# A change to a kernel

A Trainium2 kernel in raw Bass. Each change is traced through the code before it is run; then its result is given, and at the end why.

## The inputs

From the reference program:

~~~python
D_MODEL = 2048
BATCH = 1
SEQ = 256
DEPTH = 1
HEAD_DIM = 128
MIX_WIDTH = D_MODEL
A_HEADS = MIX_WIDTH // (2 * HEAD_DIM)
B_HEADS = MIX_WIDTH // (2 * HEAD_DIM)
A_WIDTH = A_HEADS * HEAD_DIM
B_WIDTH = B_HEADS * HEAD_DIM
DIFF_DIM = HEAD_DIM // 2
IN_WIDTH = 3 * A_WIDTH + 3 * B_WIDTH
DILATED_CONFIGS = ((128, 1), (512, 4), (2048, 16))
ROPE_THETA = 500000.0
ROPE_FRACTION = 4
D_FF = ((-(-8 * D_MODEL // 3) + 255) // 256) * 256
Q_BLOCK = 128
RMS_EPS = 1e-6
SUBLN_EPS = 1e-5
NEG_INF = -1e30
RET_HEADS = 4
RET_HEAD_DIM = 256
RET_WIDTH = RET_HEADS * RET_HEAD_DIM
RET_CHUNK = 128
RET_ROPE_THETA = 10000.0
MOBA_HEADS = 8
MOBA_HEAD_DIM = 128
MOBA_WIDTH = MOBA_HEADS * MOBA_HEAD_DIM
MOBA_BLOCK = 256
MOBA_TOPK = 3
MOBA_Q_CHUNK = 64
ROT_DIM = MOBA_HEAD_DIM // 4
D_FF_2 = 5632
CONV_WIDTH = 3
EPS = 1e-6
IN_SIZES = (RET_WIDTH, RET_WIDTH, RET_WIDTH, RET_WIDTH,
            MOBA_WIDTH, MOBA_WIDTH, MOBA_WIDTH,
            D_MODEL, D_MODEL)
def setup_inputs(seed=0):
    out = dict(first_inputs(seed))
    for name, value in second_inputs(seed + 1).items():
        if name != "x":
            out[name + "_2"] = value
    return out
def setup_inputs(seed=0):
    import zlib
    import numpy as np
    out = dict(_drawn_inputs(seed))
    spreads = {}
    factors = {'lambda_qk': 8.0,
     'subln': 3.861,
     'norm_ffn': 3.301,
     'ret_norm_w_2': 3.313,
     'conv_b_2': 8.0}
    for name, (base, spread) in spreads.items():
        noise = np.random.default_rng([zlib.crc32(name.encode()), seed]).standard_normal(out[name].shape)
        drawn = base * np.exp(spread * noise) if base else spread * noise
        out[name] = __import__('jax').numpy.asarray(drawn.astype(out[name].dtype))
    for name, factor in factors.items():
        out[name] = (out[name] * factor).astype(out[name].dtype)
    return out
~~~

## The kernel

This version passes the check below. Parts that the changes do not touch are left out, as marked.

~~~python
from collections import namedtuple
from contextlib import ExitStack
import numpy as np
import concourse.bass as bass
from concourse import mybir
from concourse.alu_op_type import AluOpType as ALU
F32 = mybir.dt.float32
F32R = mybir.dt.float32r
ACT = mybir.ActivationFunctionType
AX_X = mybir.AxisListType.X
P = 128
S = 256
TOK = S // P
D = 2048
KD = D // P
N = 512
C = 4
Q = D // N
FF = 5632
NF = FF // N
HD = 128
RD = 256
RING = 4
# ... lines 24 to 28 left out
GR_COL, GM_COL = 7168, 9216
# ... lines 30 to 37 stand in the diff
ORDER_LAST2 = "P1 G2 P5 G3 U2 P6 U3 P3 P7 P2 P4 D0 D1 D2 D3".split()
ORDER_PAIR = "P1 G2 P5 U2 P3 P6 U3 P7 G3 P2 P4".split()
ORDER_PAIR_P3 = "P1 P3 P5 G2 P6 G3 P7 U2 U3 P2 P4".split()
T_FORMS = {"P5": ("B11", "B12"), "P6": ("B11", "B22"), "P7": ("B12", "B22"), "P4": ("B11", "B21"),
           "E5": ("G2", "U2"), "E46": ("G2", "U2"), "E73": ("U2", "U2")}
RAW_FORMS = {"P1": "B11", "P3": "B22", "P2": "B21", "E1": "G2"}
# ... lines 44 to 50 stand in the diff
P5_FIRST = (("round", 2), ("round", 5))
def pair_order(stage):
# ... lines 53 to 70 stand in the diff
    return [f"{c}{j}" for c in letters for j in range(n)]
# ... lines 72 to 83 left out
    stages += [(("down", i), tiles_of("D")) for i in range(1, 4)]
# ... lines 85 to 87 left out
                [((f"ffn{which}", NF), tiles_of("D"))])
# ... lines 89 to 91 left out
PROGRAM = program()
STAGE_T, STEP = {}, {}
STEPS = 0
for stage_, names_ in PROGRAM:
    STAGE_T[stage_] = STEPS
    for name_ in names_:
        STEP[stage_, name_] = STEPS
# ... lines 99 to 102 left out
FFN1_T, FFN1_DOWN_T = STAGE_T["ffn1", 0], STAGE_T["ffn1", NF]
FFN2_T, FFN2_DOWN_T = STAGE_T["ffn2", 0], STAGE_T["ffn2", NF]
Unit = namedtuple("Unit", "b_group a_group bank")
UNITS = {("round", r): Unit(2, 3, 2) if KIND[r] == "R" else Unit(0, 1, 1) for r in UNIT_ROUNDS}
UNITS.update({("merge", n): Unit(0, 1, 2 if n else 1) for n in UNIT_MERGES})
def complete(order):
    parts = {"zeta": ("P3", "E73", "U2", "U3", "P6", "E46"), "epsilon": ("P5", "E5", "U2", "U3", "P7", "E73"),
             "beta": ("E1", "G2", "G3", "P2"), "gamma": ("E46", "G2", "G3", "P4", "P7", "E73")}
    done = {}
    for block, names in parts.items():
# ... lines 113 to 121 stand in the diff
    return stage[0] if stage[0] in ("ffn1", "ffn2") else "rounds2"
# ... lines 123 to 142 left out
    steps = {0: early(1, 7),
             1: [DOWN_T[0] + k for k in range(4)] + [STEP[("round", 2), f"v{k}"] for k in range(3)],
             2: early(3, 9),
             3: [ROUND_T[3] + 10 + k for k in range(9)],
             6: early(7, 7),
             7: [STEP[("round", 7), "v3"]] + [STEP[("merge", 0), name] for name in ("P1", "G2", "P5", "U2", "P6", "U3")]}
    steps[4] = [ROUND_T[5] + 1 + k for k in range(6)]
    steps[5] = [STEP[("round", 5), name] for name in ("U3", "G3", "P4")] + early(6, 3)
# ... lines 151 to 157 left out
Y_SLOTS = 2
# ... lines 159 to 163 left out
Step = namedtuple("Step", "slot count")
Sum = namedtuple("Sum", "count slot other other_count made name after")
def plan_weights():
    loads, steps, sums, more_free = [], [], {}, {}
    free = [-1] * RAW_SLOTS
    freed_by_sum = [None] * RAW_SLOTS
    count = [0] * RAW_SLOTS
    for slot in range(RING):
        count[slot] = -1
    def load(weight, row, col, release, slots=RING, last_sum=None):
        slot = min(range(slots), key=lambda k: free[k])
        loads.append(Load(weight, row, col, slot, free[slot], freed_by_sum[slot]))
        free[slot] = release
        freed_by_sum[slot] = last_sum
        count[slot] += 1
        return Step(slot, 16 * count[slot])
# ... lines 180 to 188 left out
    def with_products(order, a_weight, a_col, b_weight, b_col, down_weight=None, down_row=0, slots=RING):
        b = len(steps)
        at = {name: b + k for k, name in enumerate(order)}
        where = {"B11": (a_weight, 0, a_col), "B12": (b_weight, 0, b_col),
                 "B21": (a_weight, N, a_col), "B22": (b_weight, N, b_col),
                 "G2": (a_weight, 2 * N, a_col), "G3": (a_weight, 3 * N, a_col),
                 "U2": (b_weight, 2 * N, b_col), "U3": (b_weight, 3 * N, b_col)}
        where.update({f"D{n}": (down_weight, down_row, n * N) for n in range(Q)})
        made = {name: at[name] - (2 if name in two_ahead(order) else 1) for name in T_FORMS if name in at}
        release = {"B11": at["P4"], "B12": at["P7"], "B22": max(at["P3"], made["P6"], made["P7"]),
                   "B21": max(at["P2"], made["P4"])}
        if "E1" in at:
            release.update({"G2": at["E46"], "U2": at["E73"]})
        here = {}
        def need(name):
            if name not in here:
                last_sum = at["P7"] if name == "B22" and release[name] == made["P7"] and slots == RING else None
                here[name] = load(*where[name], release.get(name, at.get(name)), slots, last_sum)
            return here[name]
        for name in order:
            if name in T_FORMS:
                mine, other = need(T_FORMS[name][0]), need(T_FORMS[name][1])
                after = at.get({"E5": "E1", "E46": "E5"}.get(name))
                sums[at[name]] = Sum(0, mine.slot, other.slot, other.count, made[name], name, after)
# ... lines 213 to 225 stand in the diff
        cols = [c + r % 2 * N for c in QKV_COL[KIND[r]]]
# ... lines 227 to 257 left out
    count = 0
    for t in sorted(sums, key=lambda t: (sums[t].made, t)):
        count += 2 if sums[t].name == "E46" else 1
        sums[t] = sums[t]._replace(count=count)
    return loads, steps, sums, more_free
def plan_pairs():
    count = [0, 0]
    pairs = {}
    def group(key, pair):
        pairs[key] = pair, count[pair]
        count[pair] += 1
    def alternate(keys, first=0):
        for k, key in enumerate(keys):
            group(key, (first + k) % 2)
    def ffn(which, first):
# ... lines 273 to 281 stand in the diff
        alternate([(f"ffn{which}_down", NF - 1, n) for n in range(Q)], first)
    def unit(stage, first):
# ... lines 284 to 289 left out
        if stage not in UNITS:
# ... lines 291 to 296 left out
        last = unit(stage, first)
        group((*stage, 2), 1 - last)
        return 1 - last
    last = 1
    for r in range(4):
        last = next_pair(("round", r), 1 - last)
# ... lines 303 to 306 left out
        last = next_pair(("round", r), 1 - last)
    for n in range(Q):
        first = 1 - last
# ... lines 310 to 322 left out
    used = [0] * 4
    before = {}
    def piece(key, banks):
        before[key] = {b: used[b] for b in banks}
# ... lines 327 to 378 left out
        for which in ("ab" if i == 0 else "ba"):
# ... lines 380 to 382 left out
def build(nc, ins, out):
    ctx = ExitStack()
    base = DMA_SCRATCH + 128
    def place(name, shape, dtype, at):
        return nc.alloc_sbuf_tensor_at(name, shape, dtype, offset=at)
    KB = 1024
    raw = place("w_raw", [P, RING, C, N], F32, base)
# ... lines 390 to 392 left out
    xt_hi = place("xt_hi", [P, KD, S], F32R, base + 112 * KB)
    xt_lo = place("xt_lo", [P, KD, S], F32R, base + 128 * KB)
    ph = base + 144 * KB
# ... lines 396 to 414 left out
    ht_hi = place("ht_hi", [P, C, S], F32R, ph)
    ht_lo = place("ht_lo", [P, C, S], F32R, ph + 4 * KB)
    ht_last_hi = place("ht_last_hi", [P, C, S], F32R, ph + 16 * KB)
    ht_last_lo = place("ht_last_lo", [P, C, S], F32R, ph + 20 * KB)
    gate = place("gate", [P, TOK, N], F32, ph + 8 * KB)
# ... lines 420 to 426 stand in the diff
    wide_lo = place("wide_lo", [P, 4, 2, P], F32R, ph + 63 * KB)
    a_sum_wide = place("a_sum_wide", [P, C, S], F32, ph)
    wide_sum = place("wide_sum", [P, 4, 2, P], F32, ph + 4 * KB)
    staged = [place(f"staged{k}", [P, TOK, N], F32, ph + (67 + 4 * k) * KB) for k in range(2)]
# ... lines 431 to 455 left out
    h2_hi = place("h2_hi", [P, C, S], F32R, ph)
    h2_lo = place("h2_lo", [P, C, S], F32R, ph + 4 * KB)
# ... lines 458 to 465 left out
    at = ph + 75 * KB
# ... lines 467 to 480 left out
    rstd = small("rstd", 6, TOK)
# ... lines 482 to 495 left out
    acc = ctx.enter_context(nc.psum_tensor("acc", [P, 2, TOK, N], F32))
    misc = ctx.enter_context(nc.psum_tensor("misc", [P, 4, N], F32))
    def sem(name):
        return ctx.enter_context(nc.semaphore(name))
    raw_ready = [sem(f"raw_ready{i}") for i in range(RAW_SLOTS)]
    hi_ready = sem("hi_ready")
    lo_ready = sem("lo_ready")
    first_hi_ready = sem("first_hi_ready")
    first_lo_ready = sem("first_lo_ready")
    tile_used = sem("tile_used")
    pair_read = [sem("pair0_read"), sem("pair1_read")]
    drained = [sem(f"misc{b}_drained") for b in range(4)]
# ... lines 508 to 548 left out
    hid_turned = sem("hid_turned")
# ... lines 550 to 556 left out
    conv_done = [sem("conv_a_done"), sem("conv_b_done")]
# ... lines 558 to 562 left out
    hid_ready = sem("hid_ready")
    sum_ready = sem("weight_sum_ready")
    s_sum_ready = sem("s_sum_ready")
    s_hi_done = sem("s_hi_done")
    s_lo_done = sem("s_lo_done")
    wide_sum_ready = sem("wide_sum_ready")
    wide_hi_done = sem("wide_hi_done")
    wide_lo_done = sem("wide_lo_done")
    staged_added = [sem("staged0_added"), sem("staged1_added")]
    p1_copied = sem("p1_copied")
# ... lines 573 to 579 stand in the diff
    lam_sums_ready = sem("lam_sums_ready")
    lam_exp_done = sem("lam_exp_done")
    before = plan_misc_banks()
# ... lines 583 to 589 stand in the diff
        pair, count = pairs[key]
        eng.wait_ge(pair_read[pair], count + 1)
    def bank_read(eng, key, b):
        eng.wait_ge(drained[b], before[key][b] + 1)
    def nth(stage):
        return SUM_STAGES.index(stage) + 1
# ... lines 596 to 646 left out
        for tok in range(TOK):
# ... lines 648 to 653 left out
    def _(pool):
        def load(dst, src, signal):
            pool.dma_start(dst, src).then_inc(signal, 16)
        pool.wait_ge(tile_used, 1)
# ... lines 658 to 660 left out
        load(ident[:, :], ins["ident"], ident_loaded)
        pool.wait_ge(tile_used, 5)
# ... lines 663 to 676 stand in the diff
        for i in range(1, NF):
            if i == NF - 1:
                pool.wait_ge(tile_used, STEP[("ffn2", i), "P4"] + 1)
                load(final_row[:], ins["final_norm_w_2"].partition_broadcast(P), row_loaded)
            for n in range(Q):
                group_read(pool, ("ffn2_down", i - 1, n))
                k = n % 2
                pool.dma_start(x[:, :, n * N:(n + 1) * N], staged[k][:], accum_op=ALU.add).then_inc(staged_added[k], 16)
    @block.tensor
    def _(pe):
        def products(t, parts, first=True, last=True, shared=False, between=None, signal=tile_used):
# ... lines 688 to 726 left out
        def both(banks, a_hi, a_lo):
            return [(bank, a_hi[:, :, tok * P:(tok + 1) * P], a_lo[:, :, tok * P:(tok + 1) * P])
                    for tok, bank in enumerate(banks)]
        def pair_banks(pair):
            return [acc[:, pair, tok, :] for tok in range(TOK)]
        def pair_free(key):
            pair, count = pairs[key]
            if count:
                pe.wait_ge(pair_read[pair], count)
        def bank_free(b, use):
            if isinstance(use, int) and use == 0:
                return
            pe.wait_ge(drained[b], use)
# ... lines 740 to 881 left out
        def project(t0, key, phase=None, a=(xt_hi, xt_lo), tiles=Q, after=None, wait=None):
# ... lines 883 to 893 left out
        def down(t0, what, i, a_hi, a_lo, after=None):
# ... lines 895 to 900 left out
        first, second = slice(0, P), slice(P, S)
        def pair_step(t, name, n, forms, s_hi, s_lo, banks, opened, free):
# ... lines 903 to 923 left out
            if name in WIDE_FORMS:
                parts = []
                for letter, form, j0 in WIDE_FORMS[name]:
                    new = start(letter)[0]
                    if isinstance(form, tuple):
# ... lines 929 to 935 stand in the diff
                return
            letter = {"P1": "alpha", "P6": "alpha", "P7": "alpha", "P5": "epsilon", "P3": "zeta", "P2": "beta",
                      "P4": "gamma"}[name]
            new = start(letter)
            if name in S_FORMS:
                pe.wait_ge(s_lo_done, forms)
                hi, lo = s_hi[:, S_FORMS[name]], s_lo[:, S_FORMS[name]]
            else:
                cs = slice(0, C) if name == "P1" else slice(C, 2 * C)
# ... lines 945 to 950 stand in the diff
            alpha, epsilon = pair_banks(pair_of(sums_key))
            beta, gamma, zeta = (misc[:, b, :] for b in range(3))
            banks = {"alpha": alpha, "beta": beta, "gamma": gamma, "zeta": zeta, "epsilon": epsilon}
            free = {"alpha": lambda: pair_free(sums_key), "beta": lambda: bank_free(0, before[misc_key][0]),
                    "gamma": lambda: bank_free(1, before[misc_key][1]),
                    "zeta": lambda: bank_free(2, before[misc_key][2])}
            opened = set()
            for k, name in enumerate(order_of(ffn, i)):
                t = STEP[stage, name]
                if name[0] == "D":
                    key = (f"ffn{ffn}_down", i - 1, int(name[1]))
# ... lines 962 to 969 stand in the diff
# ... lines 970 to 1015 left out
        def hid_turn(i):
            pe.wait_ge(hid_ready, i + 1)
            banks_free(("ffn1", i))
            turn(hid, (0, 1)).then_inc(hid_turned, 1)
# ... lines 1020 to 1023 left out
        def ht_ready(i):
            if i < NF - 1:
                bank_read(pe, ("ffn1", i, 1), 3)
                return
            for b in (0, 1):
                bank_read(pe, ("ffn1", i), b)
        def ffn1_after(i):
            def after(k, name):
                if k in TURNS:
# ... lines 1033 to 1042 stand in the diff
        def round_after(t):
# ... lines 1044 to 1073 left out
        def merge_down(t, n, after=None, a=(mg_hi, mg_lo)):
# ... lines 1075 to 1078 left out
            def after(t):
                if n == 1 and t == MERGE_T[1]:
                    merged_turn(0)
                if t == STEP[("merge", n), "D0"]:
                    merged_turn(n)
# ... lines 1084 to 1109 left out
            def after(k, name):
                if i == 1 and k < 2:
                    ub_turn(0, k)
                if i > 1 and k == 0:
                    ua_turn(i - 1, 1)
                if name == ("D2" if wide else "P4"):
                    ub_turn(i, 0)
                if wide and name == "P4":
                    ub_turn(i, 1)
                if name == ("D3" if wide else "D0"):
                    ua_turn(i, 0)
                    if not wide:
                        ua_turn(i, 1)
# ... lines 1123 to 1132 left out
        for tok in range(TOK):
# ... lines 1134 to 1147 left out
    def _(act):
# ... lines 1149 to 1174 left out
        def copy(dst, src, scale=1.0, func=ACT.Copy, **kw):
            return nc.scalar.activation(dst, src, func, scale=scale, **kw)
        def read_group(t, key, dst, scales, func=ACT.Copy):
# ... lines 1178 to 1181 left out
        def s_hi_piece(phase, dst, src):
            act.wait_ge(s_sum_ready, S_PHASES.index(phase) + 1)
            copy(dst[:], src[:]).then_inc(s_hi_done, 1)
# ... lines 1185 to 1309 left out
        def pair_read_by_act(t, name, order, n, scale, banks, dst_a, dst_b, a_free, b_free, p1_at=None):
            alpha, epsilon = banks
            if name == (p1_at or last_of(order, "P1", "E1")):
                act.wait_ge(tile_used, t + 1)
                a_free()
                copy(dst_a[:, 0, :], alpha, scale[:, 0:1]).then_inc(p1_copied, 1)
            if name == last_of(order, "P5", "E5"):
                act.wait_ge(tile_used, t + 1)
                b_free()
                copy(dst_b[:, 0, :], epsilon, scale[:, 0:1]).then_inc(p5_copied, 1)
            if name == last_of(order, "P7", "E73"):
                act.wait_ge(tile_used, t + 1)
                copy(dst_a[:, 1, :], alpha, scale[:, 1:2]).then_inc(p7_copied, 1)
# ... lines 1323 to 1407 left out
        for t in range(FFN1_T):
# ... lines 1409 to 1412 left out
            split(t + LEAD)
# ... lines 1414 to 1429 stand in the diff
                 misc[:, 3, :].rearrange("p (a b) -> p a b", a=2)).then_inc(hid_hi_done, 1)
        def hid_hi(i, dst=ht_hi):
            act.wait_ge(hid_turned, 2 * (NF - 1) + 1)
            for b in range(2):
                copy(dst[:, 2 * b:2 * b + 2, :],
# ... lines 1435 to 1444 stand in the diff
                pieces(FFN1_T)
            if k == 1:
                root(1)
            if k == 3:
                act.wait_ge(rstd_ready, 2)
# ... lines 1450 to 1470 stand in the diff
            t = FFN1_DOWN_T + k
            split(t + LEAD)
# ... lines 1473 to 1495 left out
        def merged_hi(n, dst=mg_hi):
# ... lines 1497 to 1546 left out
        def product_hi(i, dst=h2_hi):
            act.wait_ge(prod_done, i + 1)
            copy(dst[:], conv_a[:]).then_inc(h2_hi_done, 1)
        for k in range(8):
# ... lines 1551 to 1556 left out
            if k == 3:
                act.wait_ge(rstd_ready, 5)
# ... lines 1559 to 1565 stand in the diff
            if k == 7:
# ... lines 1567 to 1569 left out
        for i in range(1, NF):
            wide = "E1" in order_of(2, i)
            for k, name in enumerate(order_of(2, i)):
# ... lines 1573 to 1585 left out
                if k == (4 if i == 1 else 2):
                    act.wait_ge(tile_used, STAGE_T["ffn2", i])
# ... lines 1588 to 1592 left out
                if name == ("D3" if wide else "D0"):
                    last_tap(i, "a", 0)
# ... lines 1595 to 1601 stand in the diff
                act.wait_ge(last_down_read, Q * tok + q + 1)
# ... lines 1603 to 1615 left out
    def _(dve):
        links = [0]
        def link(ins_):
            ins_.then_inc(dve_link, 1)
            links[0] += 1
            dve.wait_ge(dve_link, links[0])
        def weight_sum(t):
            form = sums[t]
            dve.wait_ge(raw_ready[form.other], form.other_count)
            if form.after is not None:
                dve.wait_ge(lo_ready, form.after + 1)
            mine, other = raw_tile(form.slot), raw_tile(form.other)
            low, high = slice(0, 2), slice(2, C)
            if form.name == "E5":
                nc.vector.tensor_tensor(mine[:, low], other[:, low], mine[:, low], ALU.subtract).then_inc(sum_ready, 1)
            elif form.name == "E46":
# ... lines 1632 to 1637 stand in the diff
                nc.vector.tensor_tensor(mine, other, mine, ALU.subtract).then_inc(sum_ready, 1)
# ... lines 1639 to 1666 left out
        def minus_hi(dst, src, hi, gain=None):
# ... lines 1668 to 1716 left out
        def pair_of_columns(t, front=False):
# ... lines 1718 to 1723 left out
            banks = (misc[:, bank, :], *pair_tiles(a_key), *pair_tiles(b_key))
            read = {"epsilon": pair_read[pair_of(b_key)], "gamma": pair_read[pair_of(a_key)]}
            pair_read_by_dve(t, name, pair_order(stage), nth(stage), scale, banks, *pair_results(stage), read)
# ... lines 1727 to 1745 stand in the diff
            dve.wait_ge(s_hi_done, S_PHASES.index(phase) + 1)
            nc.vector.tensor_tensor(lo[:], src[:], hi[:].bitcast(F32), ALU.subtract).then_inc(s_lo_done, 1)
        def wide_sums(xt_phase):
            for b in (0, 1):
                bank_read(dve, ("xt", xt_phase, 2), b)
            cs = slice(2 * C, 3 * C)
            link(nc.vector.tensor_tensor(a_sum_wide[:], xt_hi[:, cs, :].bitcast(F32), xt_lo[:, cs, :].bitcast(F32), ALU.add))
            a11, a12, a21, a22 = (a_sum_wide[:, 2 * k:2 * k + 2, tok * P:(tok + 1) * P]
                                  for tok in range(TOK) for k in range(2))
            nc.vector.tensor_tensor(wide_sum[:, 2], a11, a21, ALU.subtract)
            link(nc.vector.tensor_tensor(wide_sum[:, 0], a21, a22, ALU.add))
            link(nc.vector.tensor_tensor(wide_sum[:, 1], wide_sum[:, 0], a11, ALU.subtract))
            nc.vector.tensor_tensor(wide_sum[:, 3], a12, wide_sum[:, 1], ALU.subtract).then_inc(wide_sum_ready, 1)
        def wide_lo_piece(count):
            dve.wait_ge(wide_hi_done, count)
            nc.vector.tensor_tensor(wide_lo[:], wide_sum[:], wide_hi[:].bitcast(F32), ALU.subtract).then_inc(wide_lo_done, 1)
# ... lines 1762 to 2023 left out
        def gated(t):
# ... lines 2025 to 2031 left out
            end.then_inc(pair_read[pair], 1)
            group_read(dve, ("ffn1", 0, "b"))
            dve.sem_inc(hid_ready, 1)
        def results_read(ffn, i, t, name, dst_a, dst_b):
            stage = (f"ffn{ffn}", i)
            alpha, epsilon = pair_tiles((*stage, "sums"))
            banks = (alpha, misc[:, 0, :], misc[:, 1, :], misc[:, 2, :], epsilon)
            read = {"zeta": drained[2], "epsilon": pair_read[pair_of((*stage, "sums"))], "beta": drained[0],
# ... lines 2040 to 2049 stand in the diff
            rows = slice(2 * half, 2 * half + 2)
            minus_hi(ht_lo[:, rows, :], misc[:, 3, :].rearrange("p (a b) -> p a b", a=2),
                     ht_hi[:, rows, :]).then_inc(drained[3], 1)
        def hid_lo(i, hi=ht_hi, lo=ht_lo):
            for b in range(2):
                dve.wait_ge(hid_hi_done, i * 2 + b + 1)
                minus_hi(lo[:, 2 * b:2 * b + 2, :], misc[:, b, :].rearrange("p (a b) -> p a b", a=2),
                         hi[:, 2 * b:2 * b + 2, :]).then_inc(drained[b], 1)
        for k in range(8):
# ... lines 2059 to 2062 left out
            if k == 1:
# ... lines 2064 to 2087 stand in the diff
                    hid_lo(i, ht_last_hi, ht_last_lo)
        for k in range(4):
# ... lines 2090 to 2096 stand in the diff
            if k > 0:
# ... lines 2098 to 2143 left out
        def merged_lo(n, hi=mg_hi, lo=mg_lo):
# ... lines 2145 to 2192 left out
        def product_lo(i, hi=h2_hi, lo=h2_lo):
            dve.wait_ge(h2_hi_done, i + 1)
            nc.vector.tensor_tensor(lo[:], conv_a[:], hi[:].bitcast(F32), ALU.subtract).then_inc(h2_ready, 1)
        for k in range(8):
# ... lines 2197 to 2205 left out
            if k == 3:
                wide_sums(3)
# ... lines 2208 to 2214 stand in the diff
        for i in range(1, NF):
            wide = "E1" in order_of(2, i)
# ... lines 2217 to 2241 left out
        def gain_of_last(tok, q):
            dve.wait_ge(sumsq_done, 40 + Q * tok + q + 1)
            xs = x[:, tok, q * N:(q + 1) * N]
            nc.vector.tensor_tensor(xs, xs, final_row[:, q * N:(q + 1) * N], ALU.mult).then_inc(x_gained, 1)
        split(FFN2_DOWN_T + LEAD)
        dve.wait_ge(row_loaded, 32)
# ... lines 2248 to 2254 stand in the diff
                    gain_of_last(tok, n - 1)
            one = slice(tok, tok + 1)
            dve.wait_ge(sumsq_done, 40 + Q * (tok + 1))
            link(nc.vector.tensor_reduce(var[:, 5, one], sumsq[:, 5, tok], AX_X, ALU.add))
            nc.vector.tensor_scalar(var[:, 5, one], var[:, 5, one], 1.0 / D, 1e-6, ALU.mult,
                                    ALU.add).then_inc(var_ready, 1)
            dve.wait_ge(sd_ready, 6 + tok)
            nc.vector.reciprocal(rstd[:, 5, one], sd[:, 5, one]).then_inc(rstd_ready, 1)
# ... lines 2263 to 2304 left out
    rows = [inputs[n].reshape(-1, P) for n in
            ("norm_attn", "norm_ffn", "attn_norm_w_2", "ffn_norm_w_2", "norm_final", "ret_norm_w_2", "subln")]
# ... lines 2307 to 2316 left out
~~~

## The check

Each version is built for the chip and then run in the instruction-level simulator with its race detector on. The run must end, and the outputs must be finite and agree with the reference within bounds. A version can fail by a data race, a semaphore race, a deadlock, NaN or inf, wrong values, a read of memory that it has not written, or a refusal by the build. The simulator fills memory that was never written with NaN and refuses most reads of bytes that still belong to an earlier tile.

## Change 1, to the kernel above

~~~diff
--- before.py
+++ after.py
@@ -30,8 +30,8 @@
 KIND = "AABBRRMM"
 HEADS = [2 if k == "R" else 4 for k in KIND]
 HEAD0 = [sum(HEADS[:r]) for r in range(len(KIND))]
-ORDER_WIDE = "P1 G3 P3 E1 D0 P5 E5 D1 E46 P6 U3 P7 P2 E73 D2 P4 D3".split()
-ORDER_WIDE_LAST = "P1 G3 E1 D0 P5 E5 U3 E46 P6 D1 E73 P2 P7 P4 P3 D2 D3".split()
+ORDER_TWO = "P1 Q1 P5 Q5 D0 P6 Q6 D1 P7 P3 Q7 Q3 D2 P2 P4 Q2 Q4 D3".split()
+ORDER_TWO_LAST = "P1 Q1 P5 Q5 D0 P6 Q6 D1 P7 Q7 P3 Q3 P2 Q2 P4 Q4 D2 D3".split()
 ORDER_WIDE2 = "P1 E1 G3 P5 E5 D0 U3 E46 P3 P6 D1 P7 E73 P2 D2 P4 D3".split()
 TURNS = (0, 1)
 ORDER_WIDE2_FIRST = "P1 E1 G3 P5 E5 U3 E46 D0 P3 P6 D1 P7 P2 E73 D2 P4 D3".split()
@@ -44,7 +44,8 @@
 WIDE_FORMS = {"E1": (("alpha", (0, 0), 0), ("beta", (0, 1), 2)), "E5": (("epsilon", 0, 0),),
               "E46": (("alpha", 1, 0), ("gamma", (1, 1), 2)), "E73": (("alpha", 2, 0), ("zeta", 3, 2))}
 S_FORMS = {"P5": 0, "P6": 1, "P7": 2, "P3": 3}
-RAW_SLOTS = 6
+RAW_SLOTS = 7
+FFN_SLOTS = {1: 7, 2: 6}
 UNIT_ROUNDS = (1, 2, 4, 5, 6, 7)
 UNIT_MERGES = (0, 1, 2, 3)
 P3_ROUNDS = (1, 7)
@@ -53,18 +54,16 @@
     return ORDER_PAIR_P3 if stage[0] == "round" and stage[1] in P3_ROUNDS else ORDER_PAIR
 def order_of(ffn, i):
     if ffn == 1:
-        return ORDER_WIDE if i < NF - 1 else ORDER_WIDE_LAST
+        return ORDER_TWO if i < NF - 1 else ORDER_TWO_LAST
     return ORDER_WIDE2_FIRST if i == 1 else ORDER_WIDE2 if i < NF - 1 else ORDER_LAST2
 def two_ahead(order):
     if order in (ORDER_PAIR, ORDER_PAIR_P3):
         return "P7", "P4"
-    if order is ORDER_WIDE:
-        return "E73", "P7"
     if order is ORDER_WIDE2:
         return "P7", "P5", "E5"
     if order is ORDER_WIDE2_FIRST:
         return "P7", "E5", "E73"
-    return ("P7",) if order is ORDER_WIDE_LAST else ()
+    return ()
 def last_of(order, *names):
     return max((name for name in names if name in order), key=order.index)
 def tiles_of(*letters, n=Q):
@@ -113,9 +112,9 @@
         done.setdefault(last_of(order, *names), []).append(block)
     return done
 UNIT_STEP = {STEP[stage_, name_]: (stage_, name_) for stage_ in UNITS for name_ in pair_order(stage_)}
-SUM_STAGES = [stage_ for stage_, names_ in PROGRAM if "P1" in names_]
+SUM_STAGES = [stage_ for stage_, names_ in PROGRAM if "P1" in names_ and "Q1" not in names_]
 ROUNDS_1 = [r for r in UNIT_ROUNDS if r < 4]
-S_PHASES = (["rounds1"] if ROUNDS_1 else []) + ["ffn1", "rounds2", "ffn2"]
+S_PHASES = (["rounds1"] if ROUNDS_1 else []) + ["ffn1", "ffn1q", "rounds2", "ffn2"]
 def s_phase(stage):
     if stage[0] == "round" and stage[1] < 4:
         return "rounds1"
@@ -213,13 +212,43 @@
                 steps.append(Step(mine.slot, None))
             else:
                 steps.append(need(RAW_FORMS.get(name, name)))
+    def with_two_groups(order, a_weight, a_col, b_weight, b_col, down_weight, down_row):
+        b = len(steps)
+        at = {name: b + k for k, name in enumerate(order)}
+        where, release, forms, raws = {}, {}, {}, {}
+        for g, row in (("P", 0), ("Q", 2 * N)):
+            where.update({g + "11": (a_weight, row, a_col), g + "12": (b_weight, row, b_col),
+                          g + "21": (a_weight, row + N, a_col), g + "22": (b_weight, row + N, b_col)})
+            release.update({g + "11": at[g + "4"], g + "12": at[g + "7"],
+                            g + "22": max(at[g + "3"], at[g + "6"] - 1, at[g + "7"] - 1),
+                            g + "21": max(at[g + "2"], at[g + "4"] - 1)})
+            forms.update({g + "5": (g + "11", g + "12"), g + "6": (g + "11", g + "22"),
+                          g + "7": (g + "12", g + "22"), g + "4": (g + "11", g + "21")})
+            raws.update({g + "1": g + "11", g + "2": g + "21", g + "3": g + "22"})
+        where.update({f"D{n}": (down_weight, down_row, n * N) for n in range(Q)})
+        here = {}
+        def need(name):
+            if name not in here:
+                here[name] = load(*where[name], release.get(name, at.get(name)), FFN_SLOTS[1])
+            return here[name]
+        for name in order:
+            if name in forms:
+                mine, other = (need(tile) for tile in forms[name])
+                sums[at[name]] = Sum(0, mine.slot, other.slot, other.count, at[name] - 1, "N" + name[1], None)
+                steps.append(Step(mine.slot, None))
+            else:
+                steps.append(need(raws.get(name, name)))
     def ffn(which, down_weight, a_weight, a_col, b_weight, b_col):
         free[RING:] = [len(steps) + 9] * (RAW_SLOTS - RING)
         project(a_weight, [a_col])
         project(b_weight, [b_col])
         for i in range(1, NF):
+            if which == 1:
+                with_two_groups(order_of(which, i), a_weight, a_col + i * N, b_weight, b_col + i * N, down_weight,
+                                (i - 1) * N)
+                continue
             with_products(order_of(which, i), a_weight, a_col + i * N, b_weight, b_col + i * N, down_weight,
-                          (i - 1) * N, RAW_SLOTS)
+                          (i - 1) * N, FFN_SLOTS[2])
         more_free[which] = max(free[RING:])
         down(down_weight, (NF - 1) * N)
     def block_round(r, weight):
@@ -273,9 +302,9 @@
         alternate([(f"ffn{which}", 0, "a"), (f"ffn{which}", 0, "b")], first)
         for i in range(1, NF):
             group((f"ffn{which}", i, "sums"), first)
-            if "E1" in order_of(which, i):
+            if which == 1 or "E1" in order_of(which, i):
                 for n in range(Q):
-                    spare = order_of(which, i) is ORDER_WIDE_LAST and n == 2
+                    spare = order_of(which, i) is ORDER_TWO_LAST and n == 2
                     group((f"ffn{which}_down", i - 1, n), first if spare else 1 - first)
             else:
                 alternate([(f"ffn{which}_down", i - 1, n) for n in range(Q)], first)
@@ -420,7 +449,12 @@
     hid = place("hid", [P, TOK, N], F32, ph + 12 * KB)
     s1_hi = place("s1_hi", [P, 4, C, P], F32R, ph + 16 * KB)
     s1_lo = place("s1_lo", [P, 4, C, P], F32R, ph + 24 * KB)
-    raw_more = place("w_raw_more", [P, RAW_SLOTS - RING, C, N], F32, ph + 40 * KB)
+    raw_more = place("w_raw_more", [P, 2, C, N], F32, ph + 40 * KB)
+    raw_seventh = place("w_raw_seventh", [P, C, N], F32, ph + 32 * KB)
+    q1_hi = place("q1_hi", [P, 4, C, P], F32R, ph + 59 * KB)
+    q1_lo = place("q1_lo", [P, 4, C, P], F32R, ph + 67 * KB)
+    a_sum_q = place("a_sum_q", [P, 2 * C, S], F32, ph + 32 * KB)
+    s_sum_q = place("s_sum_q", [P, 4, C, P], F32, ph)
     a_sum = place("a_sum", [P, 2 * C, S], F32, ph + 40 * KB)
     s_sum = place("s_sum", [P, 4, C, P], F32, ph + 48 * KB)
     wide_hi = place("wide_hi", [P, 4, 2, P], F32R, ph + 59 * KB)
@@ -573,7 +607,12 @@
     p5_copied = sem("p5_copied")
     p6_added = sem("p6_added")
     p7_copied = sem("p7_copied")
-    silu_gate_done = sem("silu_gate_done")
+    beta_seeded = sem("beta_seeded_with_alpha")
+    zeta_seeded = sem("zeta_seeded_with_alpha")
+    gamma_seeded = sem("gamma_seeded_with_alpha")
+    epsilon_copied = sem("epsilon_copied")
+    alpha_copied = sem("alpha_copied")
+    x_seeded = sem("x_seeded")
     ret_gate_done = sem("ret_gate_done")
     sigmoid_done = sem("sigmoid_done")
     sub8_done = sem("sub8_done")
@@ -583,7 +622,7 @@
     loads, steps, sums, more_free = plan_weights()
     pairs = plan_pairs()
     def raw_tile(slot):
-        return raw[:, slot] if slot < RING else raw_more[:, slot - RING]
+        return raw[:, slot] if slot < RING else raw_seventh[:] if slot == 6 else raw_more[:, slot - RING]
     def pair_of(key):
         return pairs[key][0]
     def group_read(eng, key):
@@ -663,14 +702,8 @@
         load(mask_a[:], ins["mask_a"], tables_loaded)
         load(mult_a[:], ins["mult_a"], tables_loaded)
         load(taps[:], ins["taps"], tables_loaded)
-        pool.wait_ge(tile_used, FFN1_T + 1)
+        pool.wait_ge(lo_ready, more_free[1] + 1)
         load(final_row[:], ins["norm_final"].partition_broadcast(P), row_loaded)
-        for i in range(1, NF):
-            for n in range(Q):
-                group_read(pool, ("ffn1_down", i - 1, n))
-                k = n % 2
-                pool.dma_start(x[:, :, n * N:(n + 1) * N], staged[k][:], accum_op=ALU.add).then_inc(staged_added[k], 16)
-        pool.wait_ge(lo_ready, more_free[1] + 1)
         load(decay[:], ins["decay"], tables2_loaded)
         load(rope_r[:], ins["rope_r"], tables2_loaded)
         load(causal[:], ins["causal"], tables2_loaded)
@@ -929,7 +962,7 @@
                         cs, rows = slice(2 * C + 2 * form[1], 2 * C + 2 * form[1] + 2), (first, second)[form[0]]
                         hi, lo = xt_hi[:, cs, rows], xt_lo[:, cs, rows]
                     else:
-                        pe.wait_ge(wide_lo_done, 1 if t < FFN2_T else 2)
+                        pe.wait_ge(wide_lo_done, 1)
                         hi, lo = wide_hi[:, form], wide_lo[:, form]
                     parts.append((banks[letter], hi, lo, j0, new))
                 wide_products(t, parts)
@@ -945,6 +978,47 @@
                 rows = second if name == "P4" else first
                 hi, lo = xt_hi[:, cs, rows], xt_lo[:, cs, rows]
             products(t, [(banks[letter], hi, lo)], first=new, shared=True)
+        def set_bits():
+            for b in range(3):
+                bank_free(b, before["sums1", 1][b])
+                nc.tensor.matmul(misc[:, b, :], xt_hi[:, 0, 0:P], xt_hi[:, 0:2, :], start=True, stop=True)
+        def seeded_iteration(i, after, within=None):
+            stage, order = ("ffn1", i), order_of(1, i)
+            sums_key = (*stage, "sums")
+            alpha, epsilon = pair_banks(pair_of(sums_key))
+            banks = {"1": alpha, "6": alpha, "7": alpha, "5": epsilon, "2": misc[:, 0, :], "4": misc[:, 1, :],
+                     "3": misc[:, 2, :]}
+            for k, name in enumerate(order):
+                t = STEP[stage, name]
+                if name[0] == "D":
+                    n = int(name[1])
+                    key = ("ffn1_down", i - 1, n)
+                    if n == 0:
+                        ht_ready(i - 1)
+                    pe.wait_ge(x_seeded, Q * (i - 1) + n + 1)
+                    products(t, both(pair_banks(pair_of(key)), ht_hi, ht_lo), first=False, shared=True,
+                             between=within and within.get(name))
+                    after(k, name)
+                    continue
+                form = name[1]
+                if name == "P1":
+                    pair_free(sums_key)
+                if name == "P6":
+                    pe.wait_ge(beta_seeded, i)
+                if name == "P7":
+                    pe.wait_ge(zeta_seeded, i)
+                if name == "P4":
+                    pe.wait_ge(gamma_seeded, i)
+                if form in "5673":
+                    pe.wait_ge(s_lo_done, S_PHASES.index("ffn1" if name[0] == "P" else "ffn1q") + 1)
+                    s_hi, s_lo = (s1_hi, s1_lo) if name[0] == "P" else (q1_hi, q1_lo)
+                    hi, lo = s_hi[:, S_FORMS["P" + form]], s_lo[:, S_FORMS["P" + form]]
+                else:
+                    b = (0 if form == "1" else 1) + (0 if name[0] == "P" else 2)
+                    cs, rows = slice(C * b, C * b + C), second if form == "4" else first
+                    hi, lo = xt_hi[:, cs, rows], xt_lo[:, cs, rows]
+                products(t, [(banks[form], hi, lo)], first=name in ("P1", "P5"), shared=True)
+                after(k, name)
         def ffn_iteration(ffn, i, s_hi, s_lo, ready, after, within=None):
             stage = (f"ffn{ffn}", i)
             sums_key, misc_key = (*stage, "sums"), (f"sums{ffn}", i)
@@ -962,8 +1036,7 @@
                     pair_free(key)
                     if name == "D0":
                         ready(i - 1)
-                    products(t, both(pair_banks(pair_of(key)), *((ht_hi, ht_lo) if ffn == 1 else (h2_hi, h2_lo))),
-                             between=within and within.get(name))
+                    products(t, both(pair_banks(pair_of(key)), h2_hi, h2_lo), between=within and within.get(name))
                 else:
                     pair_step(t, name, nth(stage), s_done(stage), s_hi, s_lo, banks, opened, free)
                 after(k, name)
@@ -1033,10 +1106,10 @@
                     hid_turn_half(i - 1, TURNS.index(k))
             return after
         project(FFN1_T, ("ffn1", 0, "a"), 1, after=small_pieces)
+        set_bits()
         project(FFN1_T + 4, ("ffn1", 0, "b"))
         for i in range(1, NF):
-            ffn_iteration(1, i, s1_hi, s1_lo, ht_ready, ffn1_after(i),
-                          {"D3": lambda: hid_turn(NF - 1)} if i == NF - 1 else None)
+            seeded_iteration(i, ffn1_after(i), {"D3": lambda: hid_turn(NF - 1)} if i == NF - 1 else None)
         ht_ready(NF - 1)
         down(FFN1_DOWN_T, "ffn1_down", NF - 1, ht_last_hi, ht_last_lo,
              after=lambda t: xt_piece(2, t - ROUND_T[4] + 3) if t > ROUND_T[4] - 4 else None)
@@ -1414,16 +1487,53 @@
             pieces(t)
             if ROUNDS_1 and t == 7:
                 s_hi_piece("rounds1", sa_hi, sa_sum)
-        def stage_quarter(ffn, i, t, n):
-            key = (f"ffn{ffn}_down", i - 1, n)
-            m = Q * (i - 1) + n if ffn == 1 else Q * (NF - 1 + i - 1) + n
+        def seed_x(m):
+            i, n = m // Q + 1, m % Q
+            if i == NF:
+                return
+            pair, count = pairs["ffn1_down", i - 1, n]
+            act.wait_ge(pair_read[pair], count)
+            group_read(act, ("ffn1_down", i - 2, n) if i > 1 else ("down", 3, n))
+            copy(acc[:, pair], x[:, :, n * N:(n + 1) * N]).then_inc(x_seeded, 1)
+        def x_back(i, t, n):
+            pair = pair_of(("ffn1_down", i - 1, n))
+            act.wait_ge(tile_used, t + 1)
+            copy(x[:, :, n * N:(n + 1) * N], acc[:, pair]).then_inc(pair_read[pair], 1)
+            seed_x(Q * (i - 1) + n + 1)
+        def seeds(i, t, name):
+            order, scale = order_of(1, i), rstd[:, 1, :]
+            pair = pair_of(("ffn1", i, "sums"))
+            alpha, epsilon = acc[:, pair, 0, :], acc[:, pair, 1, :]
+            used = before["sums1", i]
+            if name == last_of(order, "P1", "Q1"):
+                act.wait_ge(drained[0], used[0])
+                act.wait_ge(tile_used, t + 1)
+                copy(misc[:, 0, :], alpha).then_inc(beta_seeded, 1)
+            if name == last_of(order, "P5", "Q5"):
+                act.wait_ge(hid_turned, 2 * i)
+                act.wait_ge(tile_used, t + 1)
+                copy(hid[:, 0, :], epsilon, scale[:, 0:1]).then_inc(epsilon_copied, 1)
+            if name == last_of(order, "P6", "Q6"):
+                act.wait_ge(drained[2], used[2])
+                act.wait_ge(tile_used, t + 1)
+                copy(misc[:, 2, :], alpha).then_inc(zeta_seeded, 1)
+            if name == last_of(order, "P7", "Q7"):
+                act.wait_ge(drained[1], used[1])
+                act.wait_ge(tile_used, t + 1)
+                copy(misc[:, 1, :], alpha).then_inc(gamma_seeded, 1)
+                copy(hid[:, 1, :], alpha, scale[:, 1:2]).then_inc(alpha_copied, 1)
+            for tok, last in enumerate((last_of(order, "P2", "Q2"), last_of(order, "P4", "Q4"))):
+                if name == last:
+                    act.wait_ge(hid_ready, i)
+                    act.wait_ge(tile_used, t + 1)
+                    copy(gate[:, tok, :], misc[:, tok, :], scale[:, tok:tok + 1], ACT.Silu).then_inc(drained[tok], 1)
+        def stage_quarter(i, t, n):
+            key = ("ffn2_down", i - 1, n)
+            m = Q * (i - 1) + n
             act.wait_ge(tile_used, t + 1)
             if m > 1:
                 act.wait_ge(staged_added[m % 2], 16 * (m // 2))
             copy(staged[m % 2][:], acc[:, pair_of(key)]).then_inc(pair_read[pair_of(key)], 1)
-        def silu_gate(i, tok):
-            bank_read(act, ("sums1", i), tok)
-            nc.scalar.activation(gate[:, tok, :], gate[:, tok, :], ACT.Silu).then_inc(silu_gate_done, 1)
         def hid_hi_half(i, half):
             act.wait_ge(hid_turned, 2 * i + half + 1)
             copy(ht_hi[:, 2 * half:2 * half + 2, :],
@@ -1435,10 +1545,9 @@
                      misc[:, b, :].rearrange("p (a b) -> p a b", a=2)).then_inc(hid_hi_done, 1)
         def products_read(ffn, i, t, name, dst_a, dst_b):
             stage = (f"ffn{ffn}", i)
-            pair_read_by_act(t, name, order_of(ffn, i), nth(stage), rstd[:, 1 if ffn == 1 else 4, :],
+            pair_read_by_act(t, name, order_of(ffn, i), nth(stage), rstd[:, 4, :],
                              pair_tiles((*stage, "sums")), dst_a, dst_b,
-                             lambda: act.wait_ge(*((hid_ready, i) if ffn == 1 else (conv_done[0], 4 * i))),
-                             lambda: act.wait_ge(*((hid_turned, 2 * i) if ffn == 1 else (conv_done[1], 4 * i))))
+                             lambda: act.wait_ge(conv_done[0], 4 * i), lambda: act.wait_ge(conv_done[1], 4 * i))
         for k in range(8):
             split(FFN1_T + k + LEAD)
             if k == 0:
@@ -1450,21 +1559,18 @@
                 read_group(FFN1_T + k, ("ffn1", 0, "a"), gate, rstd[:, 1, :], ACT.Silu)
             if k == 4:
                 s_hi_piece("ffn1", s1_hi, s_sum)
-                act.wait_ge(wide_sum_ready, 1)
-                copy(wide_hi[:], wide_sum[:]).then_inc(wide_hi_done, 1)
+                s_hi_piece("ffn1q", q1_hi, s_sum_q)
         for i in range(1, NF):
             for k, name in enumerate(order_of(1, i)):
                 t = STEP[("ffn1", i), name]
                 split(t + LEAD)
-                products_read(1, i, t, name, gate, hid)
+                seeds(i, t, name)
                 if k in TURNS:
                     hid_hi_half(i - 1, TURNS.index(k))
-                silus = ("D2", "D3") if i < NF - 1 else ("D2", "D2")
-                for tok in range(TOK):
-                    if name == silus[tok]:
-                        silu_gate(i, tok)
+                if i == 1 and k == 1:
+                    seed_x(0)
                 if name[0] == "D":
-                    stage_quarter(1, i, t, int(name[1]))
+                    x_back(i, t, int(name[1]))
                 if i == NF - 1 and name == "D2":
                     hid_hi(i, ht_last_hi)
         for k in range(4):
@@ -1559,7 +1665,7 @@
                 read_group(t, ("ffn2", 0, "a"), u_a, rstd[:, 4, :])
             if k == 4:
                 s_hi_piece("ffn2", s2_hi, s_sum)
-                act.wait_ge(wide_sum_ready, 2)
+                act.wait_ge(wide_sum_ready, 1)
                 copy(wide_hi[:], wide_sum[:]).then_inc(wide_hi_done, 1)
             if k in (4, 5):
                 last_tap(0, "a", k - 4)
@@ -1595,7 +1701,7 @@
                     if not wide:
                         last_tap(i, "a", 1)
                 if name[0] == "D":
-                    stage_quarter(2, i, t, int(name[1]))
+                    stage_quarter(i, t, int(name[1]))
         split(FFN2_DOWN_T + LEAD)
         for tok in range(TOK):
             for q in range(Q):
@@ -1632,6 +1738,10 @@
                 nc.vector.tensor_tensor(mine[:, low], other[:, high], mine[:, low], ALU.subtract).then_inc(sum_ready, 1)
                 dve.wait_ge(sum_ready, form.count - 1)
                 nc.vector.tensor_tensor(mine[:, high], mine[:, high], mine[:, low], ALU.subtract).then_inc(sum_ready, 1)
+            elif form.name == "N6":
+                nc.vector.tensor_tensor(mine, mine, other, ALU.subtract).then_inc(sum_ready, 1)
+            elif form.name == "N4":
+                nc.vector.tensor_tensor(mine, other, mine, ALU.add).then_inc(sum_ready, 1)
             elif form.name == "E73":
                 nc.vector.tensor_tensor(mine[:, low], mine[:, high], mine[:, low], ALU.subtract).then_inc(sum_ready, 1)
             else:
@@ -1727,19 +1837,23 @@
             if name == "P7":
                 dve.wait_ge(p7_copied, nth(stage))
                 dve.sem_inc(drained[bank], 1)
-        def s_sums(phase, xt_phase, a_all, dst):
+        def s_sums(phase, xt_phase, a_all, dst, q0=0, turned=False):
             if xt_phase == 0:
                 dve.wait_ge(xt_first_lo_done, KD)
             else:
-                for q in range(2):
+                for q in (q0, q0 + 1):
                     for b in (0, 1) if q % 2 == 0 else (2, 3):
                         bank_read(dve, ("xt", xt_phase, q), b)
-            link(nc.vector.tensor_tensor(a_all[:], xt_hi[:, 0:2 * C, :].bitcast(F32), xt_lo[:, 0:2 * C, :].bitcast(F32),
-                                         ALU.add))
+            cs = slice(q0 * C, (q0 + 2) * C)
+            link(nc.vector.tensor_tensor(a_all[:], xt_hi[:, cs, :].bitcast(F32), xt_lo[:, cs, :].bitcast(F32), ALU.add))
             a11, a12, a21, a22 = (a_all[:, k * C:(k + 1) * C, tok * P:(tok + 1) * P]
                                   for tok in range(TOK) for k in range(2))
             nc.vector.tensor_tensor(dst[:, 2], a11, a21, ALU.subtract)
             link(nc.vector.tensor_tensor(dst[:, 0], a21, a22, ALU.add))
+            if turned:
+                link(nc.vector.tensor_tensor(dst[:, 1], a11, dst[:, 0], ALU.subtract))
+                nc.vector.tensor_tensor(dst[:, 3], a12, dst[:, 1], ALU.add).then_inc(s_sum_ready, 1)
+                return
             link(nc.vector.tensor_tensor(dst[:, 1], dst[:, 0], a11, ALU.subtract))
             nc.vector.tensor_tensor(dst[:, 3], a12, dst[:, 1], ALU.subtract).then_inc(s_sum_ready, 1)
         def s_lo_piece(phase, lo, hi, src):
@@ -2040,10 +2154,21 @@
                     "gamma": drained[1]}
             pair_read_by_dve(t, name, order_of(ffn, i), nth(stage), rstd[:, 1 if ffn == 1 else 4, :], banks, dst_a, dst_b,
                              read)
+        def second_up(i):
+            pair = pair_of(("ffn1", i, "sums"))
+            dve.wait_ge(alpha_copied, i)
+            nc.vector.scalar_tensor_tensor(out=hid[:, 1, :], in0=acc[:, pair, 1, :], scalar=rstd[:, 1, 1:2],
+                                           in1=hid[:, 1, :], op0=ALU.mult, op1=ALU.add).then_inc(pair_read[pair], 1)
+        def first_up(i, t):
+            dve.wait_ge(epsilon_copied, i)
+            dve.wait_ge(tile_used, t)
+            nc.vector.scalar_tensor_tensor(out=hid[:, 0, :], in0=misc[:, 2, :], scalar=rstd[:, 1, 0:1],
+                                           in1=hid[:, 0, :], op0=ALU.mult, op1=ALU.add).then_inc(drained[2], 1)
         def gated_sums(i):
             bank_read(dve, ("sums1", i), 2)
             group_read(dve, ("ffn1", i, "sums"))
-            dve.wait_ge(silu_gate_done, 2 * i)
+            for tok in range(TOK):
+                bank_read(dve, ("sums1", i), tok)
             nc.vector.tensor_tensor(hid[:], hid[:], gate[:], ALU.mult).then_inc(hid_ready, 1)
         def hid_lo_half(i, half):
             dve.wait_ge(hid_hi_done, 2 * i + half + 1)
@@ -2064,24 +2189,27 @@
                 variance(1)
                 inverse(1)
             if k == 2:
-                s_sums("ffn1", 1, a_sum, s_sum)
+                s_sums("ffn1", 1, a_sum, s_sum, 0, True)
             if k == 3:
-                wide_sums(1)
+                s_sums("ffn1q", 1, a_sum_q, s_sum_q, 2, True)
             if k == 5:
                 s_lo_piece("ffn1", s1_lo, s1_hi, s_sum)
-            if k == 6:
-                wide_lo_piece(1)
+                s_lo_piece("ffn1q", q1_lo, q1_hi, s_sum_q)
             if k == 7:
                 gated(t)
         for i in range(1, NF):
-            for k, name in enumerate(order_of(1, i)):
+            order = order_of(1, i)
+            for k, name in enumerate(order):
                 t = STEP[("ffn1", i), name]
-                if k == 0 and i > 1:
-                    gated_sums(i - 1)
                 if i == NF - 1 and name == "D2":
                     gated_sums(i)
                 split(t + LEAD)
-                results_read(1, i, t, name, gate, hid)
+                if k > 0 and order[k - 1] == "Q7":
+                    second_up(i)
+                if k > 0 and order[k - 1] == "Q3":
+                    first_up(i, t)
+                if i < NF - 1 and name == "D3":
+                    gated_sums(i)
                 if k in TURNS:
                     hid_lo_half(i - 1, TURNS.index(k))
                 if i == NF - 1 and name == "D2":
@@ -2090,7 +2218,7 @@
             t = FFN1_DOWN_T + k
             if k < 3:
                 split(t + LEAD)
-            dve.wait_ge(staged_added[k % 2], 16 * (2 * (NF - 2) + k // 2 + 1))
+            group_read(dve, ("ffn1_down", NF - 2, k))
             add_group(t, ("ffn1_down", NF - 1, k))
             if k == 3:
                 split(t + LEAD)
@@ -2208,7 +2336,7 @@
             if k == 4:
                 s_lo_piece("ffn2", s2_lo, s2_hi, s_sum)
             if k == 5:
-                wide_lo_piece(2)
+                wide_lo_piece(1)
                 taps_on(0, "a", 0)
             if k == 6:
                 taps_on(0, "a", 1)
@@ -2248,7 +2376,7 @@
         for tok in range(TOK):
             for n in range(Q):
                 dve.wait_ge(last_down_done, Q * tok + n + 1)
-                dve.wait_ge(staged_added[n % 2], 16 * ((Q * (2 * NF - 3) + n) // 2 + 1))
+                dve.wait_ge(staged_added[n % 2], 16 * ((Q * (NF - 2) + n) // 2 + 1))
                 xs = x[:, tok, n * N:(n + 1) * N]
                 nc.vector.tensor_tensor(xs, last_bank(tok, n), xs, ALU.add).then_inc(last_down_read, 1)
                 if n > 0:
~~~

### Trace

1. Hunks in order.
- Orders: `ORDER_TWO` and `ORDER_TWO_LAST` replace the wide orders of ffn1, so two groups P and Q share one set of sums.
- `RAW_SLOTS = 7`, `FFN_SLOTS = {1: 7, 2: 6}`; `two_ahead` loses the wide cases.
- `SUM_STAGES` drops ffn1 iterations; `S_PHASES` gains "ffn1q".
- `with_two_groups` plans weight loads and N-forms.
- `plan_pairs`: every ffn1 down quarter sits in `1 - first`, except n == 2 of the last iteration, which sits in `first`.
- Placement: `raw_seventh`, `q1_hi`, `q1_lo`, `a_sum_q`, `s_sum_q`.
- Semaphores: `silu_gate_done` goes; six seed and copy semaphores arrive.
- Pool: the ffn1 accumulating DMAs go; the final_row load moves behind `more_free[1]`.
- PE: `set_bits`, `seeded_iteration`.
- ACT: `seed_x`, `x_back`, `seeds`.
- DVE: N6 and N4 forms, `s_sums` with `turned`, `second_up`, `first_up`, `gated_sums`, one wait on `staged_added` renumbered and one replaced by a `group_read`.

2. Space. `q1_hi` is 4*4*128*4 = 8192 bytes per partition, ph+59 to 67 KB; `q1_lo` is ph+67 to 75 KB, ending where `at = ph + 75 * KB` starts. The second overlaps `staged`, which ffn1 no longer writes. `raw_seventh` is 8 KB at ph+32, under `a_sum_q` (2*4*256*4 = 8 KB). `s1_lo` ends at ph+32. `s_sum_q` at ph covers `ht_hi` and `ht_lo`, which are written only from i = 1, after `s_lo_piece("ffn1q", ...)` at k == 5 on the same DVE queue; the ACT write of `ht_hi` waits on `hid_turned`, which follows `gated(t)` at k == 7. That placement holds. Slots 4 to 6 are held until step FFN1_T+9 through `free[RING:]`; the Load consumer is left out.

3. Signs of the forms. P5 takes the final else: B12 - B11 in B11's slot. N6: `mine, mine, other` gives T1 - B22, the negative of the usual T2. The `turned` branch makes dst 1 = a11 - dst 0, also negated, so the product is right. N4: B21 + (T1 - B22), the negated T4, so adding it to gamma is right. dst 3 = a12 + dst 1 equals a12 - S2. N7 is B22 - B12. The algebra agrees.

4. Are the bits set where ACT seeds PSUM? The Trainium skill's PSUM page says ScalarE writes do not change `has_written`, and a later matmul without `first_mm` adds only where the bit is set. `set_bits` writes two chunks of 256 columns, 512 in all, in banks 0 to 2, with start=True. The alpha and epsilon banks get bits from P1 and P5 with first=True. The acc banks of the down pair were covered by earlier full-width groups. Bank 3 is not seeded. The hid turn into banks 0 and 1 at the last D3 comes after Q2 and Q4. No wrong sum is seen here.

5. Ordinary iteration, i = 1, `ORDER_TWO`. After Q1, ACT copies alpha to bank 0 and signals `beta_seeded`; PE waits for it at P6 before adding to alpha. After Q6, bank 2 is seeded; PE waits at P7. After Q7, ACT copies alpha to bank 1 and to hid; PE waits `gamma_seeded` at P4. P2 runs in between on bank 0 only. `second_up(1)` waits `alpha_copied` 1 and increments `pair_read` of the sums pair; epsilon is complete since Q5 precedes Q7, and `epsilon_copied` is earlier on ACT. `first_up` waits `tile_used` t, the count that includes Q3. The new reads are ordered by these semaphores.

6. Down quarters in an ordinary iteration. `seed_x(0)` at i = 1, k == 1 waits for the pair's earlier groups and for ("down", 3, 0). Then D0 runs, `x_back` copies to x and increments `pair_read`, then `seed_x(m + 1)` waits for the same pair. Its earlier group is the quarter that ACT has just read itself, so the wait is met. For D3 the next seed is the next iteration's D0 in the same pair: also met. `group_read(act, ("ffn1_down", i - 2, n))` concerns a quarter of an earlier iteration. Middle trips run.

7. Last iteration, i = NF - 1 = 10. Here the pair changes. `spare = order_of(which, i) is ORDER_TWO_LAST and n == 2` puts key ("ffn1_down", 9, 2) in `first`, the sums pair. `group` stores `count[pair]` before incrementing it. Let ("ffn1", 10, "sums") be stored with count c; it is grouped just before the quarters. The spare quarter then has count c + 1, so a wait for c + 1 requires the read of iteration 10's sums.

Who issues that wait, and when? `ORDER_TWO_LAST` is P1 Q1 P5 Q5 D0 P6 Q6 D1 P7 Q7 P3 Q3 P2 Q2 P4 Q4 D2 D3. At D1, ACT runs `x_back(10, t, 1)`, which ends with `seed_x(Q * (i - 1) + n + 1)` = `seed_x(38)`. There 38 // 4 + 1 = 10 and 38 % 4 = 2; 10 is not NF = 11, so there is no return. ACT then executes `act.wait_ge(pair_read[pair], count)` with pair = first, count = c + 1.

8. Can c + 1 arrive? The increment for the iteration-10 sums is in `second_up(10)`: `dve.wait_ge(alpha_copied, i)` with i = 10, then `.then_inc(pair_read[pair], 1)`. The tenth `alpha_copied` increment is issued by ACT in `seeds` when name equals Q7. Q7 comes after D1 in ACT's loop, so ACT must pass the D1 wait to reach it. No printed line of `seeds` or `first_up` increments `pair_read`, and DVE calls `second_up(10)` only at P3, the step after Q7. Quarters 0, 1 and 3 of this iteration use the other pair.

So ACT waits for DVE's `second_up(10)`, and DVE waits for ACT's copy at Q7. The passing design had PE do this wait at D2, with no ACT seed issued ahead; here the one-quarter-ahead seed moves it before the sums are finished.

9. Could PE loosen it? PE finishes P7 and Q7, since `zeta_seeded` 10 was signalled at Q6, before D1. It runs P3, Q3, P2 and Q2, then stops at P4 on `gamma_seeded` 10, which also comes from ACT at Q7. D2 would need `x_seeded` 39, which ACT has not issued. No engine supplies the missing count.

10. Remaining places. The weight-slot reuse for the 22 tiles depends on the omitted Load consumer; nothing is concluded. `staged_added` for ffn2 now ends at 16 * ((4*9 + n) // 2 + 1), matching `m = Q * (i - 1) + n`. `wide_hi` counts fall to 1 together with the removed ffn1 use. The final_row consumer is left out.

11. Weighing. Seeds, signs, bits and space close in the printed lines; the slot plan is partly unseen. The ACT wait in `seed_x(38)` against `alpha_copied` 10 is a cycle on every schedule, since one order is ACT's own program order and the other is DVE's in `second_up(10)`. The forecast is a deadlock in the last ffn1 iteration, at D1.

Verdict before the run: it deadlocks (chance of passing: 4 in 100).

### Result

The version deadlocked.

~~~text
DeadlockException: Deadlock detected!
simulate(): machine quiescent with 41 timeline(s) still parked — deadlock:
  core 0 I-1086: parked on SemWait { wait: SyncWait { sync_type: semaphore, id: 108, ant_name: Some("lo_ready"), wait_mode: sem_ge_imm, wait_value: Some(258), wait_reg: None }, receive_overhead_ns: 8 }
  core 0 I-15442: parked on SemWait { wait: SyncWait { sync_type: semaphore, id: 113, ant_name: Some("pair1_read"), wait_mode: sem_ge_imm, wait_value: Some(25), wait_reg: None }, receive_overhead_ns: 4 }
  core 0 I-18919: parked on SemWait { wait: SyncWait { sync_type: semaphore, id: 107, ant_name: Some("hi_ready"), wait_mode: sem_ge_imm, wait_value: Some(248), wait_reg: None }, receive_overhead_ns: 7 }
  core 0 I-554: parked on SemWait { wait: SyncWait { sync_type: semaphore, id: 108, ant_name: Some("lo_ready"), wait_mode: sem_ge_imm, wait_value: Some(255), wait_reg: None }, receive_overhead_ns: 0 }
  core 0 I-6476: parked on SemWait { wait: SyncWait { sync_type: semaphore, id: 108, ant_name: Some("lo_ready"), wait_mode: sem_ge_imm, wait_value: Some(252), wait_reg: None }, receive_overhead_ns: 29 }
[cut]
~~~

## Why change 1 failed

Another version passed the same check. Against the failing version:

~~~diff
--- before.py
+++ after.py
@@ -1499,7 +1499,8 @@
             pair = pair_of(("ffn1_down", i - 1, n))
             act.wait_ge(tile_used, t + 1)
             copy(x[:, :, n * N:(n + 1) * N], acc[:, pair]).then_inc(pair_read[pair], 1)
-            seed_x(Q * (i - 1) + n + 1)
+            if i < NF - 1 or n == 0:
+                seed_x(Q * (i - 1) + n + 1)
         def seeds(i, t, name):
             order, scale = order_of(1, i), rstd[:, 1, :]
             pair = pair_of(("ffn1", i, "sums"))
@@ -1569,6 +1570,9 @@
                     hid_hi_half(i - 1, TURNS.index(k))
                 if i == 1 and k == 1:
                     seed_x(0)
+                if i == NF - 1 and name == "P2":
+                    seed_x(Q * (i - 1) + 2)
+                    seed_x(Q * (i - 1) + 3)
                 if name[0] == "D":
                     x_back(i, t, int(name[1]))
                 if i == NF - 1 and name == "D2":
~~~

The rule comes from the code: an engine runs its own stream in order, so it may not wait for an increment that needs its own later instruction.

In the last ffn1 iteration, i = 10, `spare` places ("ffn1_down", 9, 2) in the pair of the sums. `group` gives the sums count c and the quarter c + 1. At D1, `x_back` ends in `seed_x(38)`, whose `act.wait_ge(pair_read[pair], count)` asks for c + 1. That increment is in `second_up(10)`, which waits for the tenth `alpha_copied`. ACT issues it in `seeds` at Q7, after D1 in `ORDER_TWO_LAST`. ACT and DVE wait on each other.

The message's wait for `pair1_read` at 25 is likely this one, giving c = 24; it names no engine, and the printed lines do not give the total. The `hi_ready` and `lo_ready` waits are likely for weight splits queued behind it.

The guard `if i < NF - 1 or n == 0` removes the early seed, and `seed_x(Q * (i - 1) + 2)` now runs at P2, after Q7. This cures the cycle. The seed for D3 moves as well, though its pair made no cycle.

A chip would hang too (not run): the Trainium skill's architecture page gives each engine its own instruction stream, synchronised only by semaphores.

The trace in hindsight. Steps 7 and 8 decided it: `seed_x(38)` waits for c + 1, and the only increment follows Q7 through `alpha_copied` 10. Recounted: 38 // 4 + 1 = 10, 38 % 4 = 2, and D2 needs `x_seeded` 39. Neither is false.

Step 9 rests on left-out lines: PE reaching P4 needs split weights, and ACT splits only up to `t + LEAD`, with LEAD not printed. PE may have stopped earlier on `lo_ready`; the cycle does not depend on it. Step 1 says too much with "every ffn1 down quarter": the ("ffn1_down", NF - 1, n) quarters still alternate between the pairs. Step 10 leaves the Load consumer open, and its "22 tiles" is a miscount: `with_two_groups` loads 12 tiles per iteration, eight for P and Q and four for D0 to D3. The passing run settles for the simulator that the seven-slot plan, the seeds and the signs hold, since the repair changes only when two of the x seeds are issued. No second fault was named.

To carry over. When a prefetch or seed is issued one group ahead on an engine, check each group that changes PSUM pair: find who makes the awaited count, and whether that needs a later instruction of the same engine.
